# Transformer block, then two layers of mixed attention and product-key experts

A Trainium2 kernel in raw Bass, and a series of changes to it. Each change is traced through the code, then its result is given.

The kernel runs one attention and gated feed-forward block and then two layers of attention and product-key expert lookup over 256 tokens of width 1024. The sync queue streams weight halves through three slots of `W`; the Scalar engine copies each into `WH`, the Vector engine puts the remainder into `WL`, and the Tensor engine forms three products per matmul and increments `half_done` once per half. Python lists such as `order2` fix the sequence of steps that the Tensor, Scalar and Vector engines each follow, so the three queues meet at the same entries. Transposes and attention values pass through alternating PSUM banks as numbered fills, counted by a ready semaphore on the Tensor engine and a taken semaphore on its consumer. The gpsimd queue first copies bias rows into `na_rows`, paced by `half_done`, and in the layers gathers expert rows by index.

## The inputs

The reference program's inputs, by name, type and shape:

~~~text
x: float32 [1, 256, 1024]
rel_bias: float32 [32, 20]
attn_pre_norm: float32 [1, 1024]
w_in: float32 [1, 1024, 6912]
b_gate: float32 [1, 3, 1024]
sinks: float32 [1, 8]
w_br_a: float32 [1, 256, 1024]
w_br_b: float32 [1, 512, 1024]
w_br_c: float32 [1, 256, 1024]
w_out: float32 [1, 1024, 1024]
attn_post_norm: float32 [1, 1024]
ffn_pre_norm: float32 [1, 1024]
w_up: float32 [1, 1024, 8192]
conv_w: float32 [1, 3, 8192]
conv_b: float32 [1, 8192]
w_down: float32 [1, 4096, 1024]
ffn_post_norm: float32 [1, 1024]
norm_mix_2: float32 [2, 1024]
w_in_2: float32 [2, 1024, 4352]
gate_bias_2: float32 [2, 2, 1024]
qk_norm_2: float32 [2, 4, 64]
na_rpb_2: float32 [2, 8, 15, 31]
swa_sink_2: float32 [2, 8]
w_branch_na_2: float32 [2, 512, 1024]
w_branch_swa_2: float32 [2, 512, 1024]
w_out_2: float32 [2, 1024, 1024]
norm_ffn_2: float32 [2, 1024]
peer_query_2: float32 [2, 1024, 2048]
peer_sub_keys_2: float32 [2, 2, 128, 128]
peer_down_2: float32 [2, 16384, 1024]
peer_up_2: float32 [2, 16384, 1024]
~~~

## The kernel

This version passes the check below. Parts that the changes do not touch are left out, as marked.

~~~python
from contextlib import ExitStack, contextmanager
import numpy as np
import concourse.bass as bass
from concourse import mybir
F32 = mybir.dt.float32
F32R = mybir.dt.float32r
BF16 = mybir.dt.bfloat16
U32 = mybir.dt.uint32
ACT = mybir.ActivationFunctionType
ALU = mybir.AluOpType
AX = mybir.AxisListType
P = 128
D = 1024
S = 256
TT = S // P
KC = D // P
HD = 64
SCALE = HD ** -0.5
EPS = 1e-6
NEG = -1e30
LOWEST = -3.0e38
GC = 256
GW = KC * GC
HW = GW // 2
HC = KC // 2
SLOTS = 3
IN_QKV, IN_GATE, BR, WO = 15, 12, 4, 4
FF_BLOCKS = 32
TOK_1 = (6, 7, 8, 14)
G_GATE = IN_QKV
G_BR = IN_QKV + IN_GATE
G_WO = G_BR + BR
G_FF = G_WO + WO
G_LAYER = G_FF + FF_BLOCKS + FF_BLOCKS // 2
L_PROJ, L_GATE, L_PQ = 9, 8, 8
LG_GATE = L_PROJ
LG_BR = LG_GATE + L_GATE
LG_WO = LG_BR + BR
LG_PQ = LG_WO + WO
L_GROUPS = LG_PQ + L_PQ
LAYERS = 2
GROUPS = G_LAYER + LAYERS * L_GROUPS
HALVES, L_HALVES = 2 * GROUPS, 2 * L_GROUPS
F_HALF, L_HALF = 2 * G_FF, 2 * G_LAYER
F_BODY = 6
assert L_HALVES % SLOTS == 0 and F_BODY % SLOTS == 0
A_H, A_G, B_H, C_H = 4, 3, 8, 4
VAR = 4
EW = 384
NB_BUCKETS = 32
NQ = 8
QK_HEADS = 3 * NQ + 2
QKW = QK_HEADS * HD
EARLY = 2
ROWS = 4
GRID_W = 64
RPB_R, RPB_C = 15, 31
RPB_PAD = 2 * GRID_W - 1
NA_KK = 6
PH = 8
NKEY = 128
TOPK = 16
EXPERTS = NKEY * NKEY
PICKS = PH * TOPK
SETS, SET = 4, 2
RING = SETS * SET
PASSES = TOPK // RING
STEPS = TT * PH
USES = STEPS * PASSES
ROUTES = STEPS + 1
C_ID, C_TURN, C_BM, C_NB, C_NA, C_SW, C_COS, C_SIN, C_IOTA, C_END = np.cumsum(
# ... lines 72 to 74 left out
Q_G, Q_BG, Q_SK, Q_QKN, Q_GF, Q_KEYS, Q_END = np.cumsum(
    [0, KC, 16, NQ, QKW, D, 2 * NKEY]).tolist()
def wait_alone(eng, sem, value, passed):
    eng.wait_ge(sem, value)
    eng.sem_inc(passed, 1)
class Chain:
    def __init__(self, eng, sem):
        self.eng, self.sem, self.base, self.n = eng, sem, 0, 0
    def step(self, ins):
        self.n += 1
        return ins.then_inc(self.sem, 1)
    def sync(self):
        self.eng.wait_ge(self.sem, self.base + self.n)
    def link(self, ins):
        self.step(ins)
        self.sync()
    def restart(self):
        self.sync()
        self.eng.drain()
        self.eng.sem_clear(self.sem)
        self.base = self.n = 0
# ... lines 96 to 103 left out
def view(ap, *dims):
    return bass.AP(tensor=ap.tensor, offset=ap.offset, ap=[list(ap.ap[0])] + [list(d) for d in dims])
def build(nc, x_in, wstream, consts, onehot, relb, par1, par2, rpb, experts, out):
    ctx = ExitStack()
    with ctx:
        def sb(name, shape, dt=F32):
            return ctx.enter_context(nc.sbuf_tensor(name, shape, dt))
        def sem(name):
            return ctx.enter_context(nc.semaphore(name))
        X = sb("x", [P, TT, D])
        HN = sb("h_norm", [P, TT, D])
        FH, FL = sb("feat_hi", [P, KC, S], F32R), sb("feat_lo", [P, KC, S], F32R)
        W = sb("weights", [P, SLOTS, HW])
        WH, WL = sb("weights_hi", [P, SLOTS, HW], F32R), sb("weights_lo", [P, SLOTS, HW], F32R)
        FGH, FGL = sb("ff_gated_hi", [P, 2, S], F32R), sb("ff_gated_lo", [P, 2, S], F32R)
        CONST = sb("consts", [P, C_END])
        PAR = sb("params", [P, max(P_END, Q_END)])
        SMALL = sb("small", [P, 512])
        ZERO = sb("zero", [P, 512], BF16)
        EIDX = sb("expert_idx", [P, 2, TOPK], U32)
        GWT = sb("expert_gate", [P, 2, TOPK])
        work = sb("work", [P, 16392])
        arena = sb("arena", [P, 12800])
        ps = ctx.enter_context(nc.psum_tensor("ps", [P, 8 * 512], F32))
        na_rows = nc.dram_tensor("na_rows", [LAYERS, P, NQ, NA_KK * GRID_W], F32).ap()
        scratch = nc.dram_tensor("bias_rows", [20, VAR * EW], F32).ap()
# ... lines 130 to 145 left out
        LG = (LG0, work[:, w0:w0 + 2056])
# ... lines 147 to 167 left out
        BIAS_FILLS = (h0 - 8200) // 512
# ... lines 169 to 176 left out
        QK_PARTS = ((0, 2 * NQ), (2 * NQ, QK_HEADS))
# ... lines 178 to 200 left out
        DIAG, _ = carve(arena, c0 + 5 * TOPK, RING, P)
        junk = HN
        def bank(b, n=1):
            return ps[:, b * 512:(b + n) * 512]
        def two(t, b):
            return t[:, 2 * b:2 * b + 2, :].rearrange("p c n -> p (c n)")
# ... lines 207 to 220 left out
        bias_loaded = sem("bias_loaded")
        bias_turned, bias_taken = sem("bias_turned"), sem("bias_taken")
        dve_step, route_step = sem("dve_step"), sem("route_step")
        x_ready = sem("x_ready")
        low_scores, llow_scores = sem("low_scores"), sem("layer_low_scores")
        scores_ready, logits_ready, probs_ready = sem("scores_ready"), sem("logits_ready"), sem("probs_ready")
        pT_ready, pT_taken = sem("pT_ready"), sem("pT_taken")
        lscores_ready, llogits_ready, lprobs_ready = sem("layer_scores_ready"), sem("layer_logits_ready"), sem("layer_probs_ready")
        lpT_ready, lpT_taken = sem("layer_pT_ready"), sem("layer_pT_taken")
        ff_init, ff_conv, ff_gelu, ff_gated = sem("ff_init"), sem("ff_conv"), sem("ff_gelu"), sem("ff_gated")
        out_stored = sem("out_stored")
        gains1_loaded, gains2_loaded, par2_loaded, na_loaded, na_stored = sem("gains1_loaded"), sem("gains2_loaded"), sem("par2_loaded"), sem("na_loaded"), sem("na_stored")
        qksq_ready, qkvar_ready, qkstd_ready, qk_ready = sem("qksq_ready"), sem("qkvar_ready"), sem("qkstd_ready"), sem("qk_ready")
        sc_done, sc_ready = sem("sc_done"), sem("sc_ready")
        topd_ready, texp_ready, routed, gates_ready = sem("topd_ready"), sem("texp_ready"), sem("routed"), sem("gates_ready")
        g_landed = [sem(f"g_landed{i}") for i in range(RING)]
        set_used = [sem(f"set_used{i}") for i in range(SETS)]
        dots_ready, gelu_ready, w_ready, diag_ready = sem("dots_ready"), sem("gelu_ready"), sem("w_ready"), sem("diag_ready")
        acc_ready = sem("acc_ready")
        pool_passed, dve_passed = sem("pool_waits_passed"), sem("dve_waits_passed")
        class Norm:
            def __init__(self, name):
                self.sq = sem(name + "_squares")
                self.var = sem(name + "_var")
                self.std = sem(name + "_std")
# ... lines 246 to 252 left out
        def root_table(col):
            nc.scalar.activation(SMALL[:, col:col + 1], ident[:, 0:1], ACT.Sqrt)
# ... lines 255 to 267 left out
        def norm_dve_rstd(dve, nm, l):
            dve.wait_ge(nm.sq, l + 1)
            nc.vector.tensor_scalar(ssq, ssq, 1.0 / D, EPS, ALU.mult, ALU.add).then_inc(nm.var, 1)
            dve.wait_ge(nm.std, l + 1)
            nc.vector.reciprocal(rstd, std).then_inc(nm.rstd, 1)
            dve.wait_ge(nm.rstd, l + 1)
        def norm_dve_pre(dve, nm, l, gain_fm, gain_tok, first=None, at=0):
            norm_dve_rstd(dve, nm, l)
            if gain_tok is None:
                nc.vector.tensor_scalar(HN[:, 0, :], X[:, 0, :], rstd[:, 0:1], None, ALU.mult).then_inc(nm.hn, 1)
            else:
                for t in range(TT):
                    nc.vector.scalar_tensor_tensor(out=HN[:, t, :], in0=X[:, t, :], scalar=rstd[:, t:t + 1],
                                                   in1=gain_tok, op0=ALU.mult, op1=ALU.mult).then_inc(nm.hn, 1)
            if first is not None:
                split_lo(dve, first, at)
# ... lines 284 to 317 left out
        def norm_dve_post(dve, ch, nm, gain, src):
# ... lines 319 to 323 left out
            for t in range(TT):
                nc.vector.tensor_tensor(X[:, t, :], X[:, t, :], Y[:, t, :], ALU.add).then_inc(x_ready, 1)
        def stream(t):
            return X[:, t, :]
        def unnormed(t):
            return Y[:, t, :]
        def ff_result(t):
            return ps[:, t * D:(t + 1) * D]
        def split_hi(act, n, at=0):
# ... lines 333 to 335 left out
            if n >= SLOTS:
                act.wait_ge(half_done, base + n - SLOTS + 1)
            nc.scalar.activation(WH[:, n % SLOTS, :], W[:, n % SLOTS, :], ACT.Copy).then_inc(w_hi, 1)
        def split_lo(dve, n, at=0):
            base = 0 if isinstance(at, int) else at.halves
            dve.wait_ge(w_hi, base + n + 1)
            nc.vector.tensor_tensor(WL[:, n % SLOTS, :], W[:, n % SLOTS, :], WH[:, n % SLOTS, :], ALU.subtract).then_inc(w_lo, 1)
        def split_pe(pe, n, at=0):
            base = 0 if isinstance(at, int) else at.halves
            pe.wait_ge(w_lo, base + n + 1)
            return WH[:, n % SLOTS, :], WL[:, n % SLOTS, :]
        class At:
            def __init__(self, i, halves):
                self.halves, self.landed = i * halves, i * (16 * halves // SLOTS)
        def product(out, stat, mov, start, stop):
            nc.tensor.matmul(out, stat[0], mov[0], start=start, stop=False)
            nc.tensor.matmul(out, stat[0], mov[1], start=False, stop=False)
            return nc.tensor.matmul(out, stat[1], mov[0], start=False, stop=stop)
        def cols(pair, at, n):
            return tuple(x[:, at:at + n] for x in pair)
        def feat(c, at, n):
            return FH[:, c, at:at + n], FL[:, c, at:at + n]
# ... lines 358 to 379 left out
            def __init__(self, low, scores, logits, probs, pTr, pTt, batches, fills):
                self.low, self.scores, self.logits, self.probs = low, scores, logits, probs
                self.pTr, self.pTt = pTr, pTt
                self.batches, self.fills = batches, fills
# ... lines 384 to 413 left out
        def transposes_pe(pe, A, fill, sources, l, fills=None):
            for f in fills or range(-(-len(sources) // 4)):
                n = fill + f
                if n >= 2:
                    pe.wait_ge(A.pTt, l * A.fills + n - 1)
                for j, src in enumerate(sources[4 * f:4 * f + 4]):
                    ins = nc.tensor.transpose(ps[:, (4 + n % 2) * 512 + j * P:(4 + n % 2) * 512 + (j + 1) * P], src, ident)
                ins.then_inc(A.pTr, 1)
# ... lines 422 to 426 left out
        def probs_pe(pe, A, b, fills, l=0):
            per = b.width // P
            pe.wait_ge(A.probs, l * A.batches + b.at + 1)
            transposes_pe(pe, A, b.fill, [b.L[:, r, k * P:(k + 1) * P] for r in range(b.n) for k in range(per)], l, fills)
# ... lines 431 to 439 left out
        def logits_dve(dve, ch, A, b, l=0):
            if b.sink is not None:
                ch.step(nc.vector.tensor_copy(b.L[:, :, b.width:], b.sink.unsqueeze(2)))
            dve.wait_ge(A.scores, l * A.batches + b.at + 1)
            src, dst, bias = b.ps, b.L[:, :, 0:b.width], b.bias
            if len(bias.shape) == 3 and bias.shape[1] != b.n:
                src = ps[:, 0:b.n * b.width].rearrange("p (n w) -> p n w", n=bias.shape[1])
                dst = LG[b.turn][:, 0:b.n * b.width].rearrange("p (n w) -> p n w", n=bias.shape[1])
            ch.link(nc.vector.scalar_tensor_tensor(out=dst, in0=src, scalar=SCALE, in1=bias,
                                                   op0=ALU.mult, op1=ALU.add))
            nc.vector.tensor_reduce(negm[b.turn][:, 0:b.n], b.L, AX.X, ALU.max, negate=True).then_inc(A.logits, 1)
# ... lines 451 to 458 left out
        def probs_dve(dve, ch, A, b, fills, l=0):
            transposed_dve(dve, A, b.fill, b.blocks, PT.rearrange("p k n -> p (k n)"), l, fills)
            if b.kind == "softmax" and fills[0] == 0:
                ch.step(nc.vector.reciprocal(rsum[b.turn][:, 0:b.n], sums[b.turn][:, 0:b.n]))
        def heads_dve(dve, ch, A, b, l=0):
            n = b.values
            dve.wait_ge(A.pTr, l * A.fills + n + 1)
            dst, src = O[:, b.q, b.col:b.col + b.n * HD], bank(4 + n % 2)[:, 0:b.n * HD]
            if b.kind == "softmax":
                ch.sync()
                nc.vector.tensor_tensor(dst.rearrange("p (n d) -> p n d", n=b.n), src.rearrange("p (n d) -> p n d", n=b.n),
                                        view(rsum[b.turn], [1, b.n], [0, HD]), ALU.mult).then_inc(A.pTt, 1)
            else:
                nc.vector.tensor_copy(dst, src).then_inc(A.pTt, 1)
        beta, keeps = LG, HN
        def stick_act(act, A, b):
            act.wait_ge(A.scores, b.at + 1)
            n = b.n * b.width
            nc.scalar.activation(beta[b.turn][:, 0:n], ps[:, 0:n], ACT.Sigmoid, scale=SCALE)
            nc.scalar.activation(keeps[:, b.turn, 0:n], ps[:, 0:n], ACT.Sigmoid, scale=-SCALE).then_inc(A.logits, 1)
# ... lines 479 to 496 left out
        def heads_first(batches):
            batches[-2].values += EARLY
            batches[-1].fill += EARLY
            batches[-1].values += EARLY
        def heads_parts(eng, A, fill, l, fills):
            for f in fills:
                n = fill + f
                src = bank(6 + f if f < EARLY else 4 + n % 2)
                if eng is nc.scalar:
                    eng.wait_ge(A.pTr, l * A.fills + n + 1)
                    nc.scalar.activation(two(FH, f), src, ACT.Copy).then_inc(heads_hi, 1)
                else:
                    eng.wait_ge(heads_hi, l * 4 + (0 if isinstance(l, int) else 4) + f + 1)
                    nc.vector.tensor_tensor(two(FL, f), src, two(FH, f), ALU.subtract).then_inc(A.pTt, 1)
# ... lines 511 to 519 left out
        def early_heads_pe(pe, A, b, taken, l=0):
            pe.wait_ge(*taken)
            pe.wait_ge(A.pTt, l * A.fills + b.fill)
            turn_heads(pe, A, b.fill + b.copies, l, range(EARLY))
# ... lines 524 to 529 left out
        def branches_pe(pe, A, fill, g0, parts, l=0, at=0):
# ... lines 531 to 533 left out
            for g in range(BR):
# ... lines 535 to 538 left out
                else:
                    group_fm(pe, g0 + g, 3 * (g % 2), at, parts=parts)
        def merge_act(act, A, fill, g0, l=0, at=0):
            heads_parts(nc.scalar, A, fill, l, range(EARLY, 4))
            for n in range(2 * g0, 2 * (g0 + BR)):
                split_hi(act, n + SLOTS, at)
            for g in range(BR):
                act.wait_ge(merged, g + 1 if isinstance(l, int) else l * BR + BR + g + 1)
                nc.scalar.activation(two(FH, g), two(MT, g), ACT.Copy).then_inc(mt_hi, 1)
        def merge_dve(dve, ch, A, fill, g0, n_br, gates, l=0, at=0):
            heads_parts(nc.vector, A, fill, l, range(EARLY, 4))
            dve.wait_ge(*gates)
            done = 0 if isinstance(l, int) else l * BR + BR
            def merge(g):
                base = 0 if isinstance(at, int) else at.halves
                dve.wait_ge(half_done, base + 2 * (g0 + g) + 2)
                b = 3 * (g % 2)
                dst = two(MT, g)
# ... lines 557 to 570 left out
            def lower(g):
                dve.wait_ge(mt_hi, done + g + 1)
                nc.vector.tensor_tensor(two(FL, g), two(MT, g), two(FH, g), ALU.subtract).then_inc(mt_lo, 1)
            for g in range(BR):
                for n in range(2 * (g0 + g), 2 * (g0 + g) + 2):
# ... lines 576 to 594 left out
        def add1(**kw):
            batches1.append(Batch(len(batches1), sum(b.fills for b in batches1), **kw))
        def half(tile3, c, h, sl):
            return tile3[HD * h:HD * (h + 1), c, sl]
        def rows_a(heads, q):
# ... lines 600 to 624 left out
        def turned(b):
            return ["G", ("T", b, range(0, min(2, b.copies)))] + (["G", ("T", b, range(2, b.copies))] if b.copies > 2 else ["G"])
        def attention(batches):
            order = []
            for b in batches[1:]:
                order += [("S", b)] + ([("V", batches[b.at - 2])] if b.at > 1 else []) + turned(batches[b.at - 1])
            return order
        def last_steps(batches):
            b, last = batches[-2:]
            return [("O", b), ("V", b), ("T", last, range(last.copies)), ("P", b), ("V", last)]
# ... lines 635 to 637 left out
        QK_FILLS = (4, 3)
# ... lines 639 to 652 left out
                    bias, sink = naB[:, :, (2 - 2 * q) * GRID_W:(2 - 2 * q) * GRID_W + S], None
                else:
                    bias = view(CONST[:, C_SW + q * S:C_SW + q * S + S], [0, NQ], [1, S])
                    sink = PAR[:, Q_SK:Q_SK + NQ]
                batches2.append(Batch(len(batches2), sum(QK_FILLS) + sum(b.fills for b in batches2), rows=rows, width=S, q=q,
                                      col=kind * NQ * HD, kind="softmax", bias=bias, sink=sink))
        fill_o2 = sum(QK_FILLS) + sum(b.fills for b in batches2)
        heads_first(batches2)
        L_FILLS = fill_o2 + 4
        AT2 = Attn(llow_scores, lscores_ready, llogits_ready, lprobs_ready, lpT_ready, lpT_taken, 4, L_FILLS)
        order2 = ["G"] * (L_PROJ - 2) + [("Q", 0, range(0, 2)), "G", ("Q", 0, range(2, 4)), "G",
                                         ("S", batches2[0]), "G", "G", ("Q", 1, range(0, 2)), ("Q", 1, range(2, 3))]
        order2 += attention(batches2) + last_steps(batches2)
        assert order2.count("G") == L_PROJ + L_GATE
        N2 = L_PROJ + L_GATE + L_PQ
        block = ctx.enter_context(nc.Block())
        @block.sync
        def _(sp):
            sp.dma_start(X[:, :, :], x_in.rearrange("(t p) d -> p t d", p=P)).then_inc(x_loaded, 16)
            sp.dma_start(CONST[:, :], consts).then_inc(const_loaded, 16)
            for n in range(SLOTS):
                sp.dma_start(W[:, n, :], wstream[n]).then_inc(w_landed[n], 16)
            whole = (HALVES - SLOTS) // SLOTS
            with sp.Fori(0, whole) as k:
                for s in range(SLOTS):
                    sp.wait_ge(w_lo, k * SLOTS + s + 1)
                    sp.dma_start(W[:, s, :], wstream[k * SLOTS + SLOTS + s]).then_inc(w_landed[s], 16)
            for n in range(SLOTS + whole * SLOTS, HALVES):
                sp.wait_ge(w_lo, n - SLOTS + 1)
                sp.dma_start(W[:, n % SLOTS, :], wstream[n]).then_inc(w_landed[n % SLOTS], 16)
            sp.wait_ge(x_ready, 2 * TT + 3 * LAYERS)
            sp.dma_start(out.rearrange("(t p) d -> p t d", p=P), X[:, :, :]).then_inc(out_stored, 16)
            sp.wait_ge(out_stored, 16)
        @block.gpsimd
        def _(pool):
            nc.gpsimd.memset(ZERO[:, :], 0.0)
            nc.gpsimd.memset(lbase, 0.0).then_inc(zeroed, 1)
            for l in range(LAYERS):
                for r in range(2):
                    for h in range(NQ):
                        pool.wait_ge(half_done, F_HALF + 2 + (l * 2 + r) * NQ + h)
                        at = ((l * NQ + h) * RPB_R + 5 - r) * GRID_W * RPB_PAD + GRID_W - 1
                        pool.dma_start(na_rows[l, r * GRID_W:(r + 1) * GRID_W, h, :].rearrange("p (k n) -> p k n", k=NA_KK),
                                       bass.AP(tensor=rpb.tensor, offset=at, ap=[[RPB_PAD - 1, GRID_W], [GRID_W * RPB_PAD, NA_KK], [1, GRID_W]])).then_inc(na_stored, 16)
            with pool.Fori(0, LAYERS) as l:
                with pool.Fori(0, STEPS // 2) as i:
                    for b in range(2):
                        wait_alone(pool, routed, l * ROUTES + i * 2 + b + 1, pool_passed)
                        for c in range(PASSES):
                            use = l * USES + i * (2 * PASSES) + b * PASSES + c
                            for q in range(SETS):
                                if (b, c, q) == (0, 0, 1):
                                    for n in range(L_HALF + L_HALVES - SLOTS, L_HALF + L_HALVES):
                                        wait_alone(pool, w_landed[n % SLOTS], At(l, L_HALVES).landed + 16 * (n // SLOTS + 1), pool_passed)
                                wait_alone(pool, set_used[q], use + 1, pool_passed)
                                for r in range(q * SET, (q + 1) * SET):
                                    nc.gpsimd.indirect_dma_start(
                                        ring[:, r, :], None, experts,
                                        bass.IndirectOffsetOnAxis(ap=EIDX[:, b, c * RING + r:c * RING + r + 1], axis=0)).then_inc(g_landed[r], 16)
        @block.tensor
        def _(pe):
# ... lines 714 to 719 left out
            ins.then_inc(erow_ready, 1)
            pe.wait_ge(const_loaded, 16)
            pe.wait_ge(zeroed, 1)
            norm_pe(pe, n_attn, 0)
            pe.wait_ge(erow_copied, 1)
            g = 0
            for what in order1:
                if what == "G":
# ... lines 728 to 730 left out
                    if g == 11:
                        b = (6 + g % 2) * 512
                        for h in range(2):
                            w = split_pe(pe, 2 * g + h)
                            for t in range(h * TT + 1 - h):
                                for c in range(KC):
# ... lines 737 to 739 left out
                                    ins = product(out, stat, mov, c == 0, c == KC - 1)
                            ins.then_inc(half_done, 1)
                    elif token_major:
                        group_tok(pe, g, 6 + g % 2)
# ... lines 744 to 771 left out
            def down(n, at, last):
                for j in range(2):
                    w = split_pe(pe, n + j, at)
                    for t in range(TT):
                        for h in range(2):
                            ins = product(bank(2 * t + h), cols((FGH[:, j, :], FGL[:, j, :]), t * P, P), cols(w, h * 512, 512),
                                          False, last and j == 1)
                    ins.then_inc(half_done, 1)
            for j in range(2):
                group_fm(pe, G_FF + j, 6 + j)
# ... lines 782 to 790 left out
            with pe.Fori(0, LAYERS) as l:
                at = At(l, L_HALVES)
                norm_pe(pe, n_mix, l)
                g = 0
                for what in order2:
                    if what == "G":
                        if g >= 2:
                            pe.wait_ge(lproj_taken, l * N2 + g - 1)
                        (group_tok if g < L_PROJ else group_fm)(pe, G_LAYER + g, 6 + g % 2, at, also=(
                            lambda c: c % 2 or pe.wait_ge(n_mix.hT, l * 4 + c // 2 + 1)) if g == 0 else None)
                        g += 1
                    elif what[0] == "Q":
                        part = what[1]
                        h0, h1 = QK_PARTS[part]
                        pe.wait_ge(qk_ready, l * 2 + part + 1)
                        transposes_pe(pe, AT2, qk_fill[part], [QK[:, t, c * P:(c + 1) * P] for c in range(h0 // 2, h1 // 2) for t in range(TT)],
                                      l, what[2])
                    elif what[0] == "S":
                        part = what[1].at // TT
                        pe.wait_ge(lpT_taken, l * L_FILLS + qk_fill[part] + QK_FILLS[part])
                        scores_pe(pe, AT2, what[1], l)
                    elif what[0] == "T":
                        pe.wait_ge(lproj_taken, l * N2 + L_PROJ)
                        probs_pe(pe, AT2, what[1], what[2], l)
                    elif what[0] == "O":
                        early_heads_pe(pe, AT2, what[1], (lproj_taken, l * N2 + L_PROJ + L_GATE), l)
                    elif what[0] == "P":
# ... lines 818 to 857 left out
        def _(act):
# ... lines 859 to 879 left out
            def take1(g):
                act.wait_ge(half_done, 2 * g + 2)
                src = bank(6 + g % 2)
                t2 = src.rearrange("p (t n) -> p t n", t=TT)
# ... lines 884 to 901 left out
            def gates_act(count, taken):
                act.wait_ge(*taken)
                gt = GT[:, 0:count, :].rearrange("p f n -> p (f n)")
                nc.scalar.activation(gt, gt, ACT.Sigmoid).then_inc(gates_on, 1)
# ... lines 906 to 932 left out
            def ff_init_act(j, cvw, done):
                act.wait_ge(half_done, done)
                for gv in range(2):
                    ins = nc.scalar.activation(ffacc[:, j, gv, :], bank(6 + j)[:, gv * S:(gv + 1) * S], ACT.Identity,
                                               scale=cvw(gv, 2), bias=cvw(gv, 3))
                ins.then_inc(ff_init, 1)
            def ff_gelu_act(blk, j):
                act.wait_ge(ff_conv, blk + 1)
                nc.scalar.activation(ffacc[:, j, 0, :], ffacc[:, j, 0, :], ACT.Gelu_apprx_tanh).then_inc(ff_gelu, 1)
            def static_taps(n):
                return lambda gv, k: PAR[:, P_CV + n * 8 + gv * 4 + k:P_CV + n * 8 + gv * 4 + k + 1]
# ... lines 944 to 952 left out
                    def taps(gv, k):
                        return PAR[:, bass.ds(i * 16 + (P_CV + 16 + j * 8 + gv * 4 + k), 1)]
# ... lines 955 to 960 left out
            root_table(301)
            act.wait_ge(half_done, L_HALF)
            norm_act(act, n_fpost, ff_result, 0)
            act.wait_ge(na_stored, LAYERS * 2 * NQ * 16)
            with act.Fori(0, LAYERS) as l:
                at = At(l, L_HALVES)
                def load():
                    act.dma_start(PAR[:, 0:Q_SK], par2[l, :, 0:Q_SK]).then_inc(gains2_loaded, 16)
                    act.dma_start(PAR[:, Q_SK:Q_END], par2[l, :, Q_SK:Q_END]).then_inc(par2_loaded, 16)
                    act.dma_start(naB, na_rows[l]).then_inc(na_loaded, 16)
# ... lines 971 to 974 left out
                def take2(g):
                    act.wait_ge(half_done, at.halves + L_HALF + 2 * g + 2)
                    t2 = bank(6 + g % 2).rearrange("p (t n) -> p t n", t=TT)
                    if g < 6:
# ... lines 979 to 989 left out
                    for part, last in enumerate((3, 6)):
                        h0, h1 = QK_PARTS[part]
                        if g == last:
                            act.wait_ge(lproj_taken, l * N2 + last + 1)
                            nc.scalar.activation(qksq[part], QK[:, :, h0 * HD:h1 * HD], ACT.Square).then_inc(qksq_ready, 1)
                        elif g == last + 1:
                            act.wait_ge(qkvar_ready, l * 2 + part + 1)
                            nc.scalar.activation(hrstd[part], hssq[part], ACT.Sqrt).then_inc(qkstd_ready, 1)
                g, due = 0, []
                for what in order2:
                    if what == "G":
                        split_hi(act, L_HALF + 2 * g + SLOTS, at)
                        if due:
                            probs_act(act, AT2, *due.pop(0), l)
                        split_hi(act, L_HALF + 2 * g + 1 + SLOTS, at)
                        take2(g)
                        g += 1
                    elif what[0] == "S":
                        due += [(what[1], 0), (what[1], 1)]
                    elif what[0] == "O":
                        heads_parts(nc.scalar, AT2, what[1].fill + what[1].copies, l, range(EARLY))
                gates_act(2 * KC, (lproj_taken, l * N2 + L_PROJ + L_GATE))
                merge_act(act, AT2, fill_o2, G_LAYER + LG_BR, l, at)
                for n in range(2 * LG_WO, 2 * LG_PQ):
                    split_hi(act, L_HALF + n + SLOTS, at)
                root_table(303)
                act.wait_ge(x_ready, l * 3 + 2 * TT + 1)
                norm_act(act, n_peer, stream, l)
                norm_act_hi(act, n_peer, l, None)
                def gate_exp(k):
                    act.wait_ge(topd_ready, l * ROUTES + k + 1)
                    nc.scalar.activation(topv, topv, ACT.Exp, bias=topneg, accum_out=esum).then_inc(texp_ready, 1)
                def take_scores(h):
                    act.wait_ge(sc_done, l * PH + h + 1)
                    nc.scalar.activation(SC[:, 0:STEPS, :, :].rearrange("p (t h) s n -> p t h (s n)", h=PH)[:, :, h, :],
                                         bank(4 + h % 2).rearrange("p (t n) -> p t n", t=TT), ACT.Copy).then_inc(sc_ready, 1)
                for j in range(L_PQ):
                    n = 2 * (LG_PQ + j) + SLOTS
                    if n < L_HALVES:
                        split_hi(act, L_HALF + n, at)
                    act.wait_ge(half_done, at.halves + L_HALF + 2 * (LG_PQ + j) + 2)
                    nc.scalar.activation(pqT[:, 2 * j:2 * j + 2, :], bank(6 + j % 2).rearrange("p (t n) -> p t n", t=TT),
                                         ACT.Copy).then_inc(lproj_taken, 1)
# ... lines 1033 to 1043 left out
                            def gelu(q):
                                act.wait_ge(dots_ready, use * SETS + q + 1)
                                nc.scalar.activation(ga[:, q * SET:(q + 1) * SET], hd[:, q * SET:(q + 1) * SET], ACT.Gelu).then_inc(gelu_ready, 1)
# ... lines 1047 to 1059 left out
        def _(dve):
# ... lines 1061 to 1063 left out
            dve.wait_ge(par1_loaded, 16)
            dve.wait_ge(const_loaded, 16)
            def take_bias():
                for n in range(BIAS_FILLS):
# ... lines 1068 to 1072 left out
            for what in order1:
# ... lines 1074 to 1078 left out
                    split_lo(dve, 2 * g + SLOTS)
                    later = [2 * g + SLOTS + 1]
                    g += 1
                    if stick:
                        stick_dve(dve, ch, AT1, stick)
                        stick = None
                elif what == "B":
                    take_bias()
                elif what[0] == "T":
                    probs_dve(dve, ch, AT1, what[1], what[2])
                elif what[0] == "V":
                    heads_dve(dve, ch, AT1, what[1])
                elif what[0] == "O":
                    heads_parts(nc.vector, AT1, what[1].fill + what[1].copies, 0, range(EARLY))
                elif what[0] == "P":
                    pass
                elif what[1].kind == "softmax":
                    logits_dve(dve, ch, AT1, what[1])
                else:
                    stick = what[1]
            for n in later:
                split_lo(dve, n)
            merge_dve(dve, ch, AT1, fill_o1, G_BR, 3, (gates_on, 1))
            for g in range(WO):
                for n in range(2 * (G_WO + g) + SLOTS, 2 * (G_WO + g) + SLOTS + 2):
                    split_lo(dve, n)
                dve.wait_ge(half_done, 2 * (G_WO + g) + 2)
                nc.vector.tensor_copy(Y[:, :, g * GC:(g + 1) * GC], bank(6 + g % 2).rearrange("p (t n) -> p t n", t=TT)).then_inc(wo_taken, 1)
            dve.wait_ge(wo_taken, WO)
# ... lines 1108 to 1122 left out
            def ff_gate_dve(blk, j):
                dve.wait_ge(ff_gelu, blk + 1)
                nc.vector.tensor_tensor(ffp[:, j, :], ffacc[:, j, 0, :], ffacc[:, j, 1, :], ALU.mult).then_inc(ff_prod, 1)
            def ff_parts_dve(blk, j):
                dve.wait_ge(ff_prod, blk + 1)
                nc.vector.tensor_copy(FGH[:, j, :], ffp[:, j, :]).then_inc(ff_hi, 1)
                dve.wait_ge(ff_hi, blk + 1)
                nc.vector.tensor_tensor(FGL[:, j, :], ffp[:, j, :], FGH[:, j, :], ALU.subtract).then_inc(ff_gated, 1)
            def static_taps(n):
                return lambda gv, k: PAR[:, P_CV + n * 8 + gv * 4 + k:P_CV + n * 8 + gv * 4 + k + 1]
# ... lines 1133 to 1138 left out
            with ch.loop(FF_BLOCKS // 2 - 1, 4) as i:
# ... lines 1140 to 1142 left out
                    def taps(gv, k):
                        return PAR[:, bass.ds(i * 16 + (P_CV + 16 + j * 8 + gv * 4 + k), 1)]
# ... lines 1145 to 1148 left out
                split_lo(dve, F_HALF + 11, at)
                dve.wait_ge(half_done, at.halves + F_HALF + 10)
                for j in range(2):
                    ff_parts_dve(i * 2 + 2 + j, j)
            dve.wait_ge(half_done, L_HALF)
            norm_dve_post(dve, ch, n_fpost, PAR[:, P_FPOST:P_FPOST + D], ff_result)
            dve.wait_ge(zeroed, 1)
            ch.restart()
            with dve.Fori(0, LAYERS) as l:
# ... lines 1158 to 1164 left out
                def los(g):
                    for n in range(2 * g + SLOTS, min(2 * g + SLOTS + 2, L_HALVES)):
                        split_lo(dve, L_HALF + n, at)
                def heads_var(part):
                    dve.wait_ge(qksq_ready, l * 2 + part + 1)
                    ch.link(nc.vector.tensor_reduce(hssq[part], qksq[part].rearrange("p t (h d) -> p (t h) d", d=HD), AX.X, ALU.add))
                    nc.vector.tensor_scalar(hssq[part], hssq[part], 1.0 / HD, EPS, ALU.mult, ALU.add).then_inc(qkvar_ready, 1)
                def heads_normed(part):
                    h0, h1 = QK_PARTS[part]
                    n = h1 - h0
                    dve.wait_ge(qkstd_ready, l * 2 + part + 1)
                    ch.link(nc.vector.reciprocal(hrstd[part], hrstd[part]))
                    qk = QK[:, :, h0 * HD:h1 * HD]
                    qk4 = qk.rearrange("p t (h d) -> p t h d", d=HD)
                    ch.link(nc.vector.tensor_tensor(qk4, qk4, view(hrstd[part], [n, TT], [1, n], [0, HD]), ALU.mult))
                    return nc.vector.tensor_tensor(qk, qk, view(PAR[:, Q_QKN + h0 * HD:Q_QKN + h1 * HD], [0, TT], [1, n * HD]), ALU.mult)
                def rotate(half):
                    q4 = QK[:, :, 2 * NQ * HD:].rearrange("p t (h s d) -> p t h s d", s=2, d=32)
                    x1, x2 = q4[:, :, :, 0, :], q4[:, :, :, 1, :]
                    cos = view(CONST[:, C_COS:C_COS + 1], [32, TT], [0, 10], [1, 32])
                    sin = view(CONST[:, C_SIN:C_SIN + 1], [32, TT], [0, 10], [1, 32])
                    r4 = [rots[j // 2][:, j % 2, :].rearrange("p (t h d) -> p t h d", t=TT, h=10) for j in range(4)]
                    if half == 0:
                        for j, (a, c) in enumerate(((x1, cos), (x2, sin), (x1, sin), (x2, cos))):
                            ch.step(nc.vector.tensor_tensor(r4[j], a, c, ALU.mult))
                        return
                    ch.sync()
                    ch.step(nc.vector.tensor_tensor(x1, r4[0], r4[1], ALU.subtract))
                    nc.vector.tensor_tensor(x2, r4[2], r4[3], ALU.add).then_inc(qk_ready, 1)
                g, later = 0, []
                for what in order2:
                    if what[0] in "GS":
                        for n in later:
                            split_lo(dve, n, at)
                        later = []
                    if what == "G":
                        split_lo(dve, L_HALF + 2 * g + SLOTS, at)
                        later = [L_HALF + 2 * g + SLOTS + 1]
                        if g in (3, 6):
                            split_lo(dve, later.pop(), at)
                            heads_var(0 if g == 3 else 1)
                        elif g == 4:
                            split_lo(dve, later.pop(), at)
                            heads_normed(0).then_inc(qk_ready, 1)
                        elif g == 8:
                            ch.link(heads_normed(1))
                        elif g in (9, 10):
                            rotate(g - 9)
                        g += 1
                    elif what[0] == "S":
                        logits_dve(dve, ch, AT2, what[1], l)
                    elif what[0] == "Q":
                        h0, h1 = QK_PARTS[what[1]]
                        transposed_dve(dve, AT2, qk_fill[what[1]], h1 - h0, qkT[:, h0 // 2:h1 // 2, :].rearrange("p c n -> p (c n)"), l, what[2])
                    elif what[0] == "T":
                        probs_dve(dve, ch, AT2, what[1], what[2], l)
                    elif what[0] == "O":
                        heads_parts(nc.vector, AT2, what[1].fill + what[1].copies, l, range(EARLY))
                    elif what[0] == "V":
                        heads_dve(dve, ch, AT2, what[1], l)
# ... lines 1225 to 1227 left out
                for g in range(WO):
                    los(LG_WO + g)
                    dve.wait_ge(half_done, at.halves + L_HALF + 2 * (LG_WO + g) + 2)
                    dst = X[:, :, g * GC:(g + 1) * GC]
                    ins = nc.vector.tensor_tensor(dst, dst, bank(6 + g % 2).rearrange("p (t n) -> p t n", t=TT), ALU.add)
# ... lines 1233 to 1235 left out
                def route(k, b):
# ... lines 1237 to 1243 left out
                    def first_keys():
                        rc.link(nc.vector.tensor_copy(keys, SC[:, bass.ds(k, 1), :, :].rearrange("p a s n -> p (a s) n")))
                        top16(keys[:, 0, :], sv[:, 0, :], si[:, 0, :])
                    def second_keys():
                        top16(keys[:, 1, :], sv[:, 1, :], si[:, 1, :])
                    def pairs():
# ... lines 1250 to 1253 left out
                        top16(cand, topv, sel[:, 0, :])
                        nc.vector.tensor_scalar(topneg, topv[:, 0:1], -1.0, None, ALU.mult).then_inc(topd_ready, 1)
                    def indices():
                        rc.sync()
# ... lines 1258 to 1270 left out
                        rc.link(nc.vector.scalar_tensor_tensor(out=eF[:, 0, :], in0=eF[:, 0, :], scalar=float(NKEY), in1=eF[:, 1, :],
                                                               op0=ALU.mult, op1=ALU.add))
                        nc.vector.tensor_scalar(EIDX[:, b, :], eF[:, 0, :], lbase, None, ALU.add).then_inc(routed, 1)
                    def gates():
                        dve.wait_ge(texp_ready, l * ROUTES + k + 1)
                        rc.link(nc.vector.reciprocal(ersum, esum))
                        nc.vector.tensor_scalar(GWT[:, b, :], topv, ersum, None, ALU.mult).then_inc(gates_ready, 1)
                        rc.restart()
                    return first_keys, second_keys, pairs, indices, gates
# ... lines 1280 to 1288 left out
                for t in range(TT):
                    with dve.Fori(0, PH // 2) as i:
                        for b in range(2):
                            k = i * 2 + (t * PH + b)
                            for c in range(PASSES):
# ... lines 1294 to 1300 left out
                                def weights(q):
                                    dve.wait_ge(gelu_ready, use * SETS + q + 1)
                                    nc.vector.tensor_tensor(gw8[:, q * SET:(q + 1) * SET], ga[:, q * SET:(q + 1) * SET],
                                                            GWT[:, b, c * RING + q * SET:c * RING + (q + 1) * SET], ALU.mult).then_inc(w_ready, 1)
                                if c == 0:
                                    dve.wait_ge(gates_ready, l * ROUTES + k + 1)
# ... lines 1307 to 1318 left out
                for t in range(TT):
                    dve.wait_ge(acc_ready, l * TT + t + 1)
                    nc.vector.tensor_tensor(X[:, t, :], X[:, t, :], ps[:, 2 * t * 512:(2 * t + 2) * 512], ALU.add).then_inc(x_ready, 1)
                ch.sync()
                nc.vector.tensor_scalar(lbase, lbase, float(EXPERTS), None, ALU.add).then_inc(dve_step, 1)
                ch.n += 1
                ch.restart()
def t5_bucket(dist):
    exact = NB_BUCKETS // 2
    nf = np.maximum(dist, 1).astype(np.float32)
    large = exact + (np.log(nf / np.float32(exact)) / np.float32(np.log(2048 / exact)) * np.float32(NB_BUCKETS - exact)).astype(np.int32)
    return np.where(dist < exact, dist, np.minimum(large, NB_BUCKETS - 1))
# ... lines 1331 to 1365 left out
def by_feature(v):
    return v.reshape(-1, P).T
def rows_on_all(v):
    return np.broadcast_to(v.reshape(1, -1), (P, v.size))
# ... lines 1370 to 1408 left out
def kernel(**inputs):
# ... lines 1410 to 1414 left out
    for name, a in laid.items():
        arrays["in_" + name] = np.ascontiguousarray(a, dtype=np.float32)
        args.append(nc.dram_tensor("in_" + name, a.shape, F32, kind="ExternalInput").ap())
    result = nc.dram_tensor("result", (S, D), F32, kind="ExternalOutput").ap()
# ... lines 1419 to 1421 left out
~~~

## The check

Each version is built for the chip and then run in the instruction-level simulator with its race detector on. The run must end, and the outputs must be finite and agree with the reference within bounds. A version can fail by a data race (a PSUM bank conflict among them), a semaphore race, a deadlock, NaN or inf, wrong values, a read of memory that it has not written, or a refusal by the build. The simulator fills memory that was never written with NaN and refuses most reads of bytes that still belong to an earlier tile.

## Change 1, to the kernel above

~~~diff
--- before.py
+++ after.py
@@ -690,7 +690,7 @@
             for l in range(LAYERS):
                 for r in range(2):
                     for h in range(NQ):
-                        pool.wait_ge(half_done, F_HALF + 2 + (l * 2 + r) * NQ + h)
+                        pool.wait_ge(half_done, F_HALF + 2 + 2 * ((l * 2 + r) * NQ + h))
                         at = ((l * NQ + h) * RPB_R + 5 - r) * GRID_W * RPB_PAD + GRID_W - 1
                         pool.dma_start(na_rows[l, r * GRID_W:(r + 1) * GRID_W, h, :].rearrange("p (k n) -> p k n", k=NA_KK),
                                        bass.AP(tensor=rpb.tensor, offset=at, ap=[[RPB_PAD - 1, GRID_W], [GRID_W * RPB_PAD, NA_KK], [1, GRID_W]])).then_inc(na_stored, 16)
~~~

The change doubles the spacing of the half_done counts at which the gpsimd queue issues its 32 bias copies into na_rows, so the last wait is for F_HALF + 64. Two things are to be checked: whether half_done reaches every one of these counts without any work that itself waits on na_stored, and whether all copies into na_rows have landed before the Scalar engine loads naB.

The 32 waits run from 72 to 72 + 2 * 31 = 134 in steps of two. The only printed wait on `na_stored` is the Scalar engine's `act.wait_ge(na_stored, LAYERS * 2 * NQ * 16)`, and two lines above it stands `act.wait_ge(half_done, L_HALF)`, with `L_HALF` = 2 * 83 = 166. `zeroed`, which the Tensor engine awaits near its start, is incremented by a memset issued before the copy loop. `half_done` is therefore past 134 before any engine stands at `na_stored`, and every copy is issued.

Two layers, two halves of 64 partitions and eight heads give 32 copies, each into its own part of `na_rows` and each adding 16. The Scalar wait is for 2 * 2 * 8 * 16 = 512, which is every increment of every copy. The Trainium skill's page "DMA: Bandwidth & Descriptors" states that each increment lands only after its engine's data, so at 512 nothing is outstanding. `act.dma_start(naB, na_rows[l])` belongs to the layer loop, which the Scalar queue enters after that wait.

Verdict: it passes the check.

Result: the version passed the check.

## Change 2, on top of change 1

~~~diff
--- before.py
+++ after.py
@@ -230,6 +230,7 @@
         ff_init, ff_conv, ff_gelu, ff_gated = sem("ff_init"), sem("ff_conv"), sem("ff_gelu"), sem("ff_gated")
         out_stored = sem("out_stored")
         gains1_loaded, gains2_loaded, par2_loaded, na_loaded, na_stored = sem("gains1_loaded"), sem("gains2_loaded"), sem("par2_loaded"), sem("na_loaded"), sem("na_stored")
+        qk_normed, turned_parts = sem("qk_normed"), sem("turned_parts")
         qksq_ready, qkvar_ready, qkstd_ready, qk_ready = sem("qksq_ready"), sem("qkvar_ready"), sem("qkstd_ready"), sem("qk_ready")
         sc_done, sc_ready = sem("sc_done"), sem("sc_ready")
         topd_ready, texp_ready, routed, gates_ready = sem("topd_ready"), sem("texp_ready"), sem("routed"), sem("gates_ready")
@@ -694,7 +695,19 @@
                         at = ((l * NQ + h) * RPB_R + 5 - r) * GRID_W * RPB_PAD + GRID_W - 1
                         pool.dma_start(na_rows[l, r * GRID_W:(r + 1) * GRID_W, h, :].rearrange("p (k n) -> p k n", k=NA_KK),
                                        bass.AP(tensor=rpb.tensor, offset=at, ap=[[RPB_PAD - 1, GRID_W], [GRID_W * RPB_PAD, NA_KK], [1, GRID_W]])).then_inc(na_stored, 16)
+            pool.wait_ge(const_loaded, 16)
             with pool.Fori(0, LAYERS) as l:
+                wait_alone(pool, qk_normed, l + 1, pool_passed)
+                q4 = QK[:, :, 2 * NQ * HD:].rearrange("p t (h s d) -> p t h s d", s=2, d=32)
+                x1, x2 = q4[:, :, :, 0, :], q4[:, :, :, 1, :]
+                cos = view(CONST[:, C_COS:C_COS + 1], [32, TT], [0, 10], [1, 32])
+                sin = view(CONST[:, C_SIN:C_SIN + 1], [32, TT], [0, 10], [1, 32])
+                r4 = [rots[j // 2][:, j % 2, :].rearrange("p (t h d) -> p t h d", t=TT, h=10) for j in range(4)]
+                for j, (a, c) in enumerate(((x1, cos), (x2, sin), (x1, sin), (x2, cos))):
+                    nc.gpsimd.tensor_tensor(r4[j], a, c, ALU.mult).then_inc(turned_parts, 1)
+                wait_alone(pool, turned_parts, l * 4 + 4, pool_passed)
+                nc.gpsimd.tensor_tensor(x1, r4[0], r4[1], ALU.subtract).then_inc(qk_ready, 1)
+                nc.gpsimd.tensor_tensor(x2, r4[2], r4[3], ALU.add).then_inc(qk_ready, 1)
                 with pool.Fori(0, STEPS // 2) as i:
                     for b in range(2):
                         wait_alone(pool, routed, l * ROUTES + i * 2 + b + 1, pool_passed)
@@ -802,7 +815,7 @@
                     elif what[0] == "Q":
                         part = what[1]
                         h0, h1 = QK_PARTS[part]
-                        pe.wait_ge(qk_ready, l * 2 + part + 1)
+                        pe.wait_ge(qk_ready, l * 3 + 2 * part + 1)
                         transposes_pe(pe, AT2, qk_fill[part], [QK[:, t, c * P:(c + 1) * P] for c in range(h0 // 2, h1 // 2) for t in range(TT)],
                                       l, what[2])
                     elif what[0] == "S":
@@ -1178,19 +1191,6 @@
                     qk4 = qk.rearrange("p t (h d) -> p t h d", d=HD)
                     ch.link(nc.vector.tensor_tensor(qk4, qk4, view(hrstd[part], [n, TT], [1, n], [0, HD]), ALU.mult))
                     return nc.vector.tensor_tensor(qk, qk, view(PAR[:, Q_QKN + h0 * HD:Q_QKN + h1 * HD], [0, TT], [1, n * HD]), ALU.mult)
-                def rotate(half):
-                    q4 = QK[:, :, 2 * NQ * HD:].rearrange("p t (h s d) -> p t h s d", s=2, d=32)
-                    x1, x2 = q4[:, :, :, 0, :], q4[:, :, :, 1, :]
-                    cos = view(CONST[:, C_COS:C_COS + 1], [32, TT], [0, 10], [1, 32])
-                    sin = view(CONST[:, C_SIN:C_SIN + 1], [32, TT], [0, 10], [1, 32])
-                    r4 = [rots[j // 2][:, j % 2, :].rearrange("p (t h d) -> p t h d", t=TT, h=10) for j in range(4)]
-                    if half == 0:
-                        for j, (a, c) in enumerate(((x1, cos), (x2, sin), (x1, sin), (x2, cos))):
-                            ch.step(nc.vector.tensor_tensor(r4[j], a, c, ALU.mult))
-                        return
-                    ch.sync()
-                    ch.step(nc.vector.tensor_tensor(x1, r4[0], r4[1], ALU.subtract))
-                    nc.vector.tensor_tensor(x2, r4[2], r4[3], ALU.add).then_inc(qk_ready, 1)
                 g, later = 0, []
                 for what in order2:
                     if what[0] in "GS":
@@ -1207,9 +1207,7 @@
                             split_lo(dve, later.pop(), at)
                             heads_normed(0).then_inc(qk_ready, 1)
                         elif g == 8:
-                            ch.link(heads_normed(1))
-                        elif g in (9, 10):
-                            rotate(g - 9)
+                            heads_normed(1).then_inc(qk_normed, 1)
                         g += 1
                     elif what[0] == "S":
                         logits_dve(dve, ch, AT2, what[1], l)
~~~

The change moves the rotation of QK's last ten heads from the Vector engine to gpsimd, with new semaphores qk_normed and turned_parts and three qk_ready increments per layer. Two things are to be checked: whether no other engine touches the bytes of rots or the rotated QK columns while gpsimd works, and whether each qk_ready wait on the Tensor engine covers exactly the writes its transposes read.

The rotated columns are 1024 to 1663. The Vector engine's last write there ends `heads_normed(1)` and increments `qk_normed`, on which gpsimd waits. Until `qk_ready` is complete, the Tensor engine stands at `("Q", 1, ...)`, the Vector engine behind those transposes, and the Scalar engine in `split_hi` of group 11, which needs a half computed after them. So only the `"S"` step of `batches2[0]` and work up to group 10 run alongside. Their printed outputs are `WH`, `WL`, `negm` and `LG`; those logits already outlived `rots` when the Vector engine rotated after `logits_dve`, so the bytes differ. What `take2` stores is left out, but the values and gates of groups 8 to 10 are likewise read only after the point of the old rotation, so they lie outside `rots` too. Within gpsimd, `wait_alone(pool, turned_parts, l * 4 + 4, pool_passed)` completes all four products before `x1` and `x2` are overwritten.

Each layer adds three to `qk_ready`: one from `heads_normed(0)` at g = 4, two from gpsimd after g = 8. Part 0 reads columns 0 to 1023 and waits for 3l + 1, which only the first increment supplies. Part 1 waits for 3l + 3, which includes both rotated halves.

Verdict: it passes the check.

Result: the version passed the check.

## Change 3, on top of change 2

~~~diff
--- before.py
+++ after.py
@@ -1019,8 +1019,6 @@
                         g += 1
                     elif what[0] == "S":
                         due += [(what[1], 0), (what[1], 1)]
-                    elif what[0] == "O":
-                        heads_parts(nc.scalar, AT2, what[1].fill + what[1].copies, l, range(EARLY))
                 gates_act(2 * KC, (lproj_taken, l * N2 + L_PROJ + L_GATE))
                 merge_act(act, AT2, fill_o2, G_LAYER + LG_BR, l, at)
                 for n in range(2 * LG_WO, 2 * LG_PQ):
@@ -1101,10 +1099,6 @@
                     probs_dve(dve, ch, AT1, what[1], what[2])
                 elif what[0] == "V":
                     heads_dve(dve, ch, AT1, what[1])
-                elif what[0] == "O":
-                    heads_parts(nc.vector, AT1, what[1].fill + what[1].copies, 0, range(EARLY))
-                elif what[0] == "P":
-                    pass
                 elif what[1].kind == "softmax":
                     logits_dve(dve, ch, AT1, what[1])
                 else:
@@ -1191,6 +1185,19 @@
                     qk4 = qk.rearrange("p t (h d) -> p t h d", d=HD)
                     ch.link(nc.vector.tensor_tensor(qk4, qk4, view(hrstd[part], [n, TT], [1, n], [0, HD]), ALU.mult))
                     return nc.vector.tensor_tensor(qk, qk, view(PAR[:, Q_QKN + h0 * HD:Q_QKN + h1 * HD], [0, TT], [1, n * HD]), ALU.mult)
+                def rotate(half):
+                    q4 = QK[:, :, 2 * NQ * HD:].rearrange("p t (h s d) -> p t h s d", s=2, d=32)
+                    x1, x2 = q4[:, :, :, 0, :], q4[:, :, :, 1, :]
+                    cos = view(CONST[:, C_COS:C_COS + 1], [32, TT], [0, 10], [1, 32])
+                    sin = view(CONST[:, C_SIN:C_SIN + 1], [32, TT], [0, 10], [1, 32])
+                    r4 = [rots[j // 2][:, j % 2, :].rearrange("p (t h d) -> p t h d", t=TT, h=10) for j in range(4)]
+                    if half == 0:
+                        for j, (a, c) in enumerate(((x1, cos), (x2, sin), (x1, sin), (x2, cos))):
+                            ch.step(nc.vector.tensor_tensor(r4[j], a, c, ALU.mult))
+                        return
+                    ch.sync()
+                    ch.step(nc.vector.tensor_tensor(x1, r4[0], r4[1], ALU.subtract))
+                    nc.vector.tensor_tensor(x2, r4[2], r4[3], ALU.add).then_inc(qk_ready, 1)
                 g, later = 0, []
                 for what in order2:
                     if what[0] in "GS":
~~~

The change removes the "O" branch from the Scalar engine's order2 loop and the "O" and "P" branches from the Vector engine's order1 loop, and defines an uncalled rotate. Two things are to be checked: whether heads_hi and FH still receive every early part that the remaining heads_parts calls and matmuls need, and whether each order1 entry still reaches a Vector branch meant for it.

In `order2` the Vector engine keeps its `"O"` step, which in layer 0 waits for `heads_hi` at 5. The first block leaves 4, and the Scalar engine's next part is f = 2 in `merge_act`, behind fills that the Vector engine's stop holds back. That is a real fault, but the layers come after `order1`, which blocks first.

In `order1`, `("O", b)` now falls to `logits_dve` or to `stick = what[1]`. Neither increments `pT_taken`; the removed `heads_parts` added two. Let c = `b.fill + b.copies`. The early parts are fills c and c + 1, `b`'s values c + 2, and the last batch starts at c + 3.

The Vector engine takes `b`'s values and brings `pT_taken` to c + 1. For fill c + 3 `transposes_pe` waits for n - 1 = c + 2, so the Tensor engine stops. The Vector engine's next step takes that same fill and waits for `pT_ready` at c + 4, one above the c + 3 reached. Each waits for the other; the uncalled `rotate` plays no part.

Verdict: it deadlocks.

Result: the version deadlocked.

~~~text
DeadlockException: Deadlock detected!
simulate(): machine quiescent with 29 timeline(s) still parked — deadlock:
  core 0 I-104: parked on SemWait { wait: SyncWait { sync_type: semaphore, id: 107, ant_name: Some("half_done"), wait_mode: sem_ge_imm, wait_value: Some(72), wait_reg: None }, receive_overhead_ns: 8 }
  core 0 I-2060: parked on DeviceAcquire { device: Engine { engine: PE, component: WAIT_STAGE }, role: OTHER, parts: DeviceParts { mask: 65535, mode: 0 } }
  core 0 I-2060: parked on SemWait { wait: SyncWait { sync_type: semaphore, id: 137, ant_name: Some("pT_taken"), wait_mode: sem_ge_imm, wait_value: Some(23), wait_reg: None }, receive_overhead_ns: 29 }
  core 0 I-2061: parked on DeviceAcquire { device: Engine { engine: PE, component: WAIT_STAGE }, role: OTHER, parts: DeviceParts { mask: 65535, mode: 0 } }
[cut]
~~~

## Change 4, on top of change 1

~~~diff
--- before.py
+++ after.py
@@ -662,7 +662,7 @@
         AT2 = Attn(llow_scores, lscores_ready, llogits_ready, lprobs_ready, lpT_ready, lpT_taken, 4, L_FILLS)
         order2 = ["G"] * (L_PROJ - 2) + [("Q", 0, range(0, 2)), "G", ("Q", 0, range(2, 4)), "G",
                                          ("S", batches2[0]), "G", "G", ("Q", 1, range(0, 2)), ("Q", 1, range(2, 3))]
-        order2 += attention(batches2) + last_steps(batches2)
+        order2 += attention(batches2) + [("V", batches2[-2]), ("T", batches2[-1], range(batches2[-1].copies)), ("V", batches2[-1])]
         assert order2.count("G") == L_PROJ + L_GATE
         N2 = L_PROJ + L_GATE + L_PQ
         block = ctx.enter_context(nc.Block())
@@ -687,6 +687,7 @@
         def _(pool):
             nc.gpsimd.memset(ZERO[:, :], 0.0)
             nc.gpsimd.memset(lbase, 0.0).then_inc(zeroed, 1)
+            pool.wait_ge(half_done, 4 * IN_QKV)
             for l in range(LAYERS):
                 for r in range(2):
                     for h in range(NQ):
~~~

The change replaces last_steps in order2 by a list without the "O" and "P" entries, and makes gpsimd wait for half_done at 4 * IN_QKV before the na_rows copies. Two things are to be checked: whether lpT_ready and lpT_taken still reach the counts that heads_first shifts by EARLY, and whether FH and FL hold all four head parts when the layer's branches_pe reads them.

`heads_first(batches2)` still runs, so `batches2[2].values`, `batches2[3].fill` and `batches2[3].values` are each raised by 2. The query and key transposes use fills 0 to 6. Each batch turns 16 blocks in four fills and adds one for its values, so batch 2 transposes in fills 17 to 20, its values carry number 23 instead of 21, and batch 3 starts at 24. Fills 21 and 22 were the early head parts of the `"O"` step, which no engine now performs.

After batch 2's transposes both counts are 21. The Tensor engine computes its values and brings `lpT_ready` to 22. `heads_dve` waits for n + 1 = 24 and takes nothing. The Tensor engine goes on to fill 24, where `transposes_pe` waits for `lpT_taken` at 23 and finds 21. Each engine holds what the other needs.

At the second place, `merge_act` and `merge_dve` produce only parts 2 and 3, so parts 0 and 1 of `FH` and `FL` are missing too; that lies after this stop. The gpsimd wait for 60 is below its next wait, 72, and changes nothing.

Verdict: it deadlocks.

Result: the version deadlocked.

~~~text
DeadlockException: Deadlock detected!
simulate(): machine quiescent with 14 timeline(s) still parked — deadlock:
  Core 0: DVE waits for PE, PE waits for DVE.
  The program has branches, so an instruction said to be still to come may never run.
  Core 0: DVE is stuck at I-7443 (EventSemaphore, just before kernel.py:469): layer_pT_ready (Sem141) is 22 and must be >= 24. PE I-3246 (Matmult, kernel.py:420) adds 1 on each pass of its loop, and PE is stuck in that loop at I-4058; 28 more instructions would add to it.
  Core 0: PE is stuck at I-4058 (Matmult, kernel.py:420): layer_pT_taken (Sem142) is 21 and must be >= 23. DVE I-7246 (TensorCopy, kernel.py:426) adds 1 on each pass of its loop, and DVE is stuck in that loop at I-7443; 28 more instructions would add to it.
[cut]
~~~
